# A change to a kernel

A Trainium2 kernel in raw Bass. Each change is traced through the code before it is run; then its result is given, and at the end why.

## The inputs

From the reference program:

~~~python
D_MODEL = 1024
BATCH = 1
SEQ = 256
DEPTH = 2
D_MIX = D_MODEL
CONV_CH = D_MIX // 2
SGU_CH = D_MIX - CONV_CH
CONV_GROUPS = 8
SGU_HEADS = 4
SGU_HEAD_DIM = SGU_CH // SGU_HEADS
CONV_WIDTH = 31
CHUNK = 128
D_IN = 2 * CONV_CH + 2 * SGU_CH
D_FF = 2816
N_EXPERTS = 8
TOP_K = 2
N_DENSE = (DEPTH + 1) // 2
N_MOE = DEPTH // 2
EPS = 1e-6
DEPTH_2 = 1
N_META = 16
BLOCK = 128
PAD = BLOCK - N_META
HEAD_DIM = 64
SB_HEADS = 8
SB_WIDTH = SB_HEADS * HEAD_DIM
SWA_Q_HEADS = 16
SWA_KV_HEADS = 2
SWA_GROUP = SWA_Q_HEADS // SWA_KV_HEADS
SWA_WIDTH = SWA_Q_HEADS * HEAD_DIM
SWA_KV_WIDTH = SWA_KV_HEADS * HEAD_DIM
WINDOW = 128
ROPE_THETA = 10000.0
RMS_EPS = 1e-6
SPLITS = (SB_WIDTH, SB_WIDTH, SB_WIDTH, SWA_WIDTH, SWA_KV_WIDTH, SWA_KV_WIDTH, SB_WIDTH, SWA_WIDTH, D_MODEL, D_MODEL)
IN_COLS = sum(SPLITS)
_drawn_inputs = setup_inputs
def setup_inputs(seed=0):
    out = dict(first_inputs(seed))
    for name, value in second_inputs(seed + 1).items():
        if name != "x":
            out[name + "_2"] = value
    return out
def setup_inputs(seed=0):
    import zlib
    import numpy as np
    out = dict(_drawn_inputs(seed))
    spreads = {}
    factors = {'conv_nb': 3.478,
     'sgu_nb': 3.863,
     'norm_gain_2': 7.977,
     'attn_sinks_2': 8.0,
     'final_norm_gain_2': 2.707}
    for name, (base, spread) in spreads.items():
        noise = np.random.default_rng([zlib.crc32(name.encode()), seed]).standard_normal(out[name].shape)
        drawn = base * np.exp(spread * noise) if base else spread * noise
        out[name] = __import__('jax').numpy.asarray(drawn.astype(out[name].dtype))
    for name, factor in factors.items():
        out[name] = (out[name] * factor).astype(out[name].dtype)
    return out
~~~

## The kernel

This version passes the check below. Parts that the changes do not touch are left out, as marked.

~~~python
import numpy as np
import concourse.bass as bass
from concourse import mybir
F32 = mybir.dt.float32
F32R = mybir.dt.float32r
BF16 = mybir.dt.bfloat16
I32 = mybir.dt.int32
ALU = mybir.AluOpType
ACT = mybir.ActivationFunctionType
AX = mybir.AxisListType
P = 128
T = 256
NB = T // P
D = 1024
KT = D // P
# ... lines 16 to 20 left out
FF = 2816
FT = FF // P
NE = 8
EPS = 1e-6
CAP = 96
STRIP = 32
STRIPS, TOKS = P // STRIP, CAP // STRIP
# ... lines 28 to 30 left out
RAWS, SPLITS = 4, 3
RAWSB = 3
SLOT = 3072
MIX_CHUNKS = 12
FFN_CHUNKS = 24
TW = 352
# ... lines 37 to 39 left out
WIDE = (384, 320)
PIECE0 = STRIPS * WIDE[0]
PIECE_TILES = tuple(w // STRIP for w in WIDE)
# ... lines 43 to 48 stand in the diff
BCH_IN, BCH_SB, BCH_SW, BCH_OUT = 25, 2, 4, 4
META = 16
# ... lines 51 to 53 left out
SWW = SWH * HD
KVW = KVH * HD
# ... lines 56 to 60 left out
def constants():
    i = np.arange(P)
    ident = np.eye(P)
# ... lines 64 to 74 left out
    stacked = (i[:, None] % 32 == np.arange(32)[None, :]).astype(float)
    mix = np.concatenate([causal, centre, mean8.reshape(P, -1), spread8.reshape(P, -1), stacked], 1)
    before = (i[:, None] < i[None, :]).astype(float)
# ... lines 78 to 84 stand in the diff
    prev = np.where(i[None, :] > i[:, None], 0.0, NEG)
    meta = np.full((P, P), NEG)
    meta[:, P - META:] = np.where(i[:, None] < P - META + np.arange(META)[None, :], 0.0, NEG)
# ... lines 88 to 94 left out
    parts = [upto, -np.ones((P, P))]
# ... lines 96 to 101 left out
def model_program(nc, a, out):
    at = [((nc.sbuf_base + 63) // 64) * 64]
# ... lines 104 to 106 left out
    def place(name, shape, dt, cursor=None):
        cur = at if cursor is None else cursor
        t = nc.alloc_sbuf_tensor_at(name, list(shape), dt, offset=cur[0])
        cur[0] += nbytes(shape, dt)
        return t
# ... lines 112 to 121 left out
    ering = place("ering", [P, ESLOTS, SLOT], F32, [ring_at])
    over_spare = [ring_at + ESLOTS * SLOT * 4]
# ... lines 124 to 130 stand in the diff
    aside = [nc.alloc_sbuf_tensor_at("aside_y", [P, 1, SLOT], F32, offset=ring_at + ESLOTS * SLOT * 4),
             nc.alloc_sbuf_tensor_at("aside_x", [P, 1, SLOT], F32, offset=at[0])]
# ... lines 133 to 142 left out
    ident, iota = small[:, 0:P], small[:, P:2 * P]
# ... lines 144 to 149 left out
    row_idx = place("row_idx", [P, 2, NB], I32)
    row_gate = place("row_gate", [P, 2, NB], F32)
# ... lines 152 to 158 stand in the diff
    stack_w = place("stack_w", [P, 2, QUADS, STEPS, 32], F32, [R0])
    conv_stack = place("conv_stack", [STEPS, 2 * QUADS, 4, 32], F32, [R0 + 8192])
    cur = [R0 + 8192]
# ... lines 162 to 196 left out
    cur = [R0]
    hT_hi = place("hT_hi", [P, FT, T], F32R, cur)
    hT_lo = place("hT_lo", [P, FT, T], F32R, cur)
    h = place("h", [P, NB, 4 * TW], F32, cur)
    assert cur[0] <= nc.sbuf_usable_end, cur
# ... lines 202 to 208 stand in the diff
    assert cur[0] <= nc.sbuf_usable_end, cur
    cur = [R0 + 33792]
    xg = place("xg", [P, D], F32, cur)
    eo = place("eo", [P, TOKS, DOWN_N], F32, cur)
    assert cur[0] <= nc.sbuf_usable_end, cur
    xs = nc.dram_tensor("xs", (ITEMS * CAP + P - CAP, D), F32, kind="Internal").ap()
    ys = nc.dram_tensor("ys", (ITEMS * CAP, D), F32, kind="Internal").ap()
# ... lines 216 to 226 stand in the diff
    assert cur[0] <= nc.sbuf_usable_end
    cur = [R0 + 22528]
# ... lines 229 to 235 left out
    chosen_b = place("chosen_b", [P, NB, NE], BF16, cur)
    total = place("total", [P, NB], F32, cur)
# ... lines 238 to 249 stand in the diff
    dest = place("dest", [P, NB, NE], F32, cur)
    same = place("same", [P, NB, NE], F32, cur)
# ... lines 252 to 261 left out
    cur = [R0]
# ... lines 263 to 292 left out
    cur = [R0]
# ... lines 294 to 299 left out
    ps = nc.alloc_psum_tensor("ps", [P, 8, 512], F32)
# ... lines 301 to 307 left out
    e_landed = w_landed + [sem(f"e_landed{s}") for s in range(RAWS, ESLOTS)]
    hi_made, lo_made, w_used = sem("hi_made"), sem("lo_made"), sem("w_used")
# ... lines 310 to 312 left out
    aside_landed, ASIDE_BEFORE = x_landed, 16
# ... lines 314 to 321 left out
    acc_ready, x_made = sem("acc_ready"), sem("x_made")
# ... lines 323 to 345 left out
    chosen_made, places_ready, routed = sem("chosen_made"), sem("places_ready"), sem("routed")
    route_hi, route_lo = sem("route_hi"), sem("route_lo")
    pick_made, rows_made = sem("pick_made"), sem("rows_made")
    g0_filled, g0_freed = sem("g0_filled"), sem("g0_freed")
    zero_landed, xs_landed, xg_landed = sem("zero_landed"), sem("xs_landed"), sem("xg_landed")
    eo_made, eo_landed, moe_added = sem("eo_made"), sem("eo_landed"), sem("moe_added")
# ... lines 352 to 354 left out
    e_ready, esilu_made, emult_made, et_made = sem("e_ready"), sem("esilu_made"), sem("emult_made"), sem("et_made")
# ... lines 356 to 390 left out
    def down_rows(e, piece):
# ... lines 392 to 423 stand in the diff
        else:
            t, piece = DOWN_TILES[j - 16], (j - 16) // 4
# ... lines 426 to 432 stand in the diff
        return ring[:, s, 0:rows * width].rearrange("p (t n) -> p t n", t=rows)
    def load(sp, c, src):
        if c >= RAWS:
            sp.wait_ge(lo_made, c - RAWS + 1)
        rows, width = src.shape[1], src.shape[2]
        sp.dma_start(slot_view(raw, c % RAWS, rows, width), src).then_inc(w_landed[c % RAWS], 16)
    def make_high(act, c):
        act.wait_ge(w_landed[c % RAWS], 16 * (c // RAWS + 1))
        if c >= SPLITS:
            act.wait_ge(w_used, c - SPLITS + 1)
        n = words(c)
        nc.scalar.activation(high[:, c % SPLITS, 0:n], raw[:, c % RAWS, 0:n], ACT.Copy).then_inc(hi_made, 1)
    def make_low(dve, c):
        dve.wait_ge(hi_made, c + 1)
        n = words(c)
        nc.vector.tensor_tensor(low[:, c % SPLITS, 0:n], raw[:, c % RAWS, 0:n], f(high[:, c % SPLITS, 0:n]),
                                ALU.subtract).then_inc(lo_made, 1)
# ... lines 450 to 456 left out
    def half_by_half(hT, lT, tiles, s, acc_of, b, starts=False):
        wh, wl = (slot_view(r, s, len(tiles), D) for r in (high, low))
        for half in range(2):
# ... lines 460 to 463 left out
            if half == 0:
                mm.then_inc(acc_ready, 1)
        return mm
    def row_product(hT, lT, tiles, s, acc_of, blocks, first, last, rings=None, done=None):
# ... lines 468 to 486 left out
    LAST_BANKS = ((2, 3, 4, 5), (0, 1, 6, 7))
# ... lines 488 to 493 stand in the diff
    m_hi_made, m_lo_made = sem("m_hi_made"), sem("m_lo_made")
# ... lines 495 to 510 left out
        first = 2 * P + 2 * HD * n + HD * which
# ... lines 512 to 529 left out
        first = c if c in COLUMN else c - 1
        rows = slice(0, 4 * P) if c == first else slice(4 * P, 8 * P)
# ... lines 532 to 581 left out
    def second_scalar(act, n_items, prepare, norm_std, xt_high, finish):
        steps = [0]
        def step(ins):
            steps[0] += 1
            ins.then_inc(act_steps, 1)
            act.wait_ge(act_steps, steps[0])
# ... lines 588 to 594 left out
        def read(n, b, func=ACT.Copy):
# ... lines 596 to 599 left out
            if n in pair:
                target = pair[n]().rearrange("p t n -> p (t n)")
# ... lines 602 to 676 left out
        finish(n_items, last=True)
# ... lines 678 to 785 left out
        part = rden[:, 0, 0:2]
# ... lines 787 to 1022 left out
        def wide(c, rows=4, width=W2):
# ... lines 1024 to 1046 left out
        def block(c, b, rows=4, width=W2):
# ... lines 1048 to 1244 left out
        def branch_chunk(c, tiles, hT, lT, banks, first, done=None):
# ... lines 1246 to 1366 left out
    with nc.Block() as block:
        @block.sync
        def _(sp):
# ... lines 1370 to 1373 left out
            for l in range(2):
                for j in range(MIX_CHUNKS):
                    load(sp, c, mixer_source(l, j))
                    if c == 0:
                        sp.dma_start(xm[:, :], a["meta_tokens_2"]).then_inc(meta_landed, 16)
                        sp.dma_start(gain_m[:, :], a["norm_gain_2"][0:1, :].to_broadcast([META, D])).then_inc(meta_landed, 16)
                    c += 1
                if l == 0:
                    for j in range(FFN_CHUNKS):
                        load(sp, c, ffn_source(j))
                        c += 1
                        if 4 <= j < 4 + ITEMS:
                            zero = a["c_zero"][0:1, :].to_broadcast([CAP, D])
                            sp.dma_start(xs_rows[j - 4, :, :], zero).then_inc(zero_landed, 16)
                            sp.dma_start(ys_rows[j - 4, :, :], zero).then_inc(zero_landed, 16)
# ... lines 1389 to 1395 stand in the diff
                    sp.wait_ge(tp_freed, FREED * i)
                first = (i + 1) * CAP
                sp.dma_start(xg[:, :], xs[first:first + P, :] if isinstance(i, int) else xs[bass.ds(first, P), :]).then_inc(xg_landed, 16)
            def load_item(i, e, last=False):
# ... lines 1400 to 1410 stand in the diff
                if j < RAWS:
                    sp.wait_ge(lo_made, MOE0 - RAWS + j + 1)
                elif j < ESLOTS:
                    sp.wait_ge(w_used, MOE0 - SPLITS + (1, 2, 3, 1)[j - RAWS])
                elif j == ESLOTS:
# ... lines 1416 to 1437 stand in the diff
            def load_gain(n, src):
                pool.wait_ge(xn_made, 4 * n if n < 5 else STREAM + NB)
                pool.dma_start(gain[:, :], src.to_broadcast([P, D])).then_inc(gain_landed[1], 16)
            def load_mix(l):
# ... lines 1442 to 1455 left out
                pool.dma_start(sgu_g[:, :], a["sgu_ng"][l:l + 1, :].to_broadcast([P, CC])).then_inc(sgu_landed, 16)
                pool.dma_start(sgu_o[:, :], a["sgu_nb"][l:l + 1, :].to_broadcast([P, CC])).then_inc(sgu_landed, 16)
# ... lines 1458 to 1516 left out
        def _(act):
# ... lines 1518 to 1535 left out
            def xt_high(tn, b, banks=(4, 5, 6, 7)):
                target = yT_hi if tn >= 4 else xT_hi
# ... lines 1538 to 1548 left out
            def mixer(l):
# ... lines 1550 to 1595 left out
                for n in range(NB * SH):
                    act.wait_ge(vnorm_ready, l + 1)
                    b, hh = n // SH, n % SH
                    part = v[:, b, hh * P:hh * P + P]
# ... lines 1600 to 1646 left out
            nc.scalar.activation(meta_s[:, 1:2], meta_s[:, 0:1], ACT.Sqrt, bias=eps[0:META, 0:1], scale=1.0 / D).then_inc(meta_act, 1)
# ... lines 1648 to 1653 left out
            def dense_silu(q):
                for b in range(NB):
                    act.wait_ge(w_used, MIX_CHUNKS + 2 * q + 1)
                    if q >= 4:
                        act.wait_ge(ht_filled, dense_free(q))
                    nc.scalar.activation(h[:, b, (q % 4) * TW:(q % 4) * TW + TW], ps[:, b, :][:, 0:TW], ACT.Silu).then_inc(silu_made, 1)
            def dense_hidden_high(m):
                act.wait_ge(ht_filled, m + 1)
                nc.scalar.activation(hT_hi[:, 2 * m:2 * m + 2, :], ps[:, TP[m % 2], :].rearrange("p (t n) -> p t n", t=2),
                                     ACT.Copy).then_inc(ht_hi, 1)
# ... lines 1664 to 1673 left out
            nc.scalar.activation(router_hi[:, :, :], router[:, :, :], ACT.Copy).then_inc(route_hi, 1)
# ... lines 1675 to 1677 left out
            norm(3)
# ... lines 1679 to 1712 stand in the diff
            with act.If(last > NE - 1):
# ... lines 1714 to 1720 stand in the diff
            made = [0]
# ... lines 1722 to 1726 left out
            def step(ins):
                steps[0] += 1
                ins.then_inc(dve_steps, 1)
                dve.wait_ge(dve_steps, steps[0])
# ... lines 1731 to 1769 left out
            def add_output(n, b):
                for half in range(2):
                    part = x[:, b, half * 512:half * 512 + 512]
# ... lines 1773 to 1792 left out
            def mixer(l):
# ... lines 1794 to 1877 left out
                for b in range(NB):
                    dve.wait_ge(sp_filled, 2 * l + b + 1)
                    dve.wait_ge(u_made, 2 * l + b + 1)
                    for hh in range(SH):
                        part = u[:, b, hh * P:hh * P + P]
# ... lines 1883 to 1917 left out
            for j in range(FFN_CHUNKS):
                low_upto(c0 + min(j + 2, FFN_CHUNKS))
                if j < 16 and j % 2 == 1:
                    q = j // 2
                    for b in range(NB):
                        dve.wait_ge(w_used, MIX_CHUNKS + 2 * q + 2)
                        dve.wait_ge(silu_made, 2 * q + b + 1)
                        part = h[:, b, (q % 4) * TW:(q % 4) * TW + TW]
                        nc.vector.tensor_tensor(part, part, ps[:, 2 + b, 0:TW], ALU.mult).then_inc(mult_made, 1)
                for m in DENSE_AFTER.get(j, ()):
                    dve.wait_ge(ht_hi, m + 1)
                    nc.vector.tensor_tensor(hT_lo[:, 2 * m:2 * m + 2, :], ps[:, TP[m % 2], :].rearrange("p (t n) -> p t n", t=2),
                                            f(hT_hi[:, 2 * m:2 * m + 2, :]), ALU.subtract).then_inc(ht_lo, 1)
            add_and_norm(1)
            dve.wait_ge(route_hi, 1)
            nc.vector.tensor_tensor(router_lo[:, :, :], router[:, :, :], f(router_hi[:, :, :]), ALU.subtract).then_inc(route_lo, 1)
# ... lines 1934 to 1948 left out
            nc.vector.tensor_scalar(chosen_b[:, :, :], rank[:, :, :], 1.5, None, ALU.is_lt).then_inc(chosen_made, 1)
            nc.vector.tensor_scalar(chosen[:, :, :], rank[:, :, :], 1.5, None, ALU.is_lt).then_inc(chosen_made, 1)
            step(nc.vector.tensor_reduce(top[:, :], logit[:, :, :], AX.X, ALU.max))
            nc.vector.tensor_tensor(share[:, :, :], logit[:, :, :],
                                    top[:, :].rearrange("p (b o) -> p b o", o=1).to_broadcast([P, NB, NE]),
                                    ALU.subtract).then_inc(logit_made, 1)
# ... lines 1955 to 1959 left out
            def add_rows(n):
                r, b = n // NB, n % NB
                dve.wait_ge(y_landed, 16 * (n + 1))
                if r:
# ... lines 1964 to 1994 stand in the diff
                    return
                dve.wait_ge(w_used, chunk(i, 15) + 1)
                dve.wait_ge(xg_landed, 16 * (i + 1))
                for t in range(TOKS):
                    for s in range(STRIPS):
                        rows = xg[STRIP * t:STRIP * t + STRIP, DOWN_N * s:DOWN_N * s + DOWN_N]
                        nc.vector.transpose(xe[STRIP * s:STRIP * s + STRIP, :, STRIP * t:STRIP * t + STRIP],
                                            rows.rearrange("p (c k) -> p k c", k=KT)).then_inc(tp_freed, 1)
            def turn_tokens(t, rows, count):
                nc.vector.transpose(xe[:, :, STRIP * t:STRIP * t + STRIP], rows.rearrange("p (c k) -> p k c", k=KT)).then_inc(count, 1)
# ... lines 2005 to 2016 stand in the diff
            step(nc.vector.reciprocal(total[:, :], total[:, :]))
            step(nc.vector.tensor_tensor(share[:, :, :], share[:, :, :],
                                         total[:, :].rearrange("p (b o) -> p b o", o=1).to_broadcast([P, NB, NE]), ALU.mult))
            def experts(row):
# ... lines 2021 to 2036 stand in the diff
            step(nc.vector.tensor_tensor(dest[:, :, :], dest[:, :, :], experts(shift[:, :]), ALU.add))
# ... lines 2038 to 2048 left out
            for k in range(EXTRA):
                step(nc.vector.tensor_scalar(dots[:, k, :], crowd_end[:, :], float(k), None, ALU.is_gt))
                step(nc.vector.scalar_tensor_tensor(which[:, k, :], crowd_at[:, :], float(k), dots[:, k, :], ALU.is_le, ALU.mult))
# ... lines 2052 to 2061 stand in the diff
                    nc.vector.tensor_scalar(pick_last[:, t, b, :].rearrange("p (s k) -> p s k", s=STRIPS),
# ... lines 2063 to 2070 stand in the diff
            n_items = last + 1
            with dve.If(last > NE - 1):
# ... lines 2073 to 2076 left out
            def add_last_item():
                dve.wait_ge(y_added, 2 * NB)
                for b in range(NB):
                    dve.wait_ge(last_filled, b + 1)
                    for half in range(2):
                        part = x[:, b, half * 512:half * 512 + 512].rearrange("p (s n) -> p s n", s=2)
                        first = LAST_BANKS[b][2 * half]
                        nc.vector.scalar_tensor_tensor(part, ps[:, first:first + 2, 0:DOWN_N], row_gate[:, 1, b:b + 1], part,
                                                       ALU.mult, ALU.add).then_inc(moe_added, 1)
# ... lines 2086 to 2089 left out
        def _(pe):
# ... lines 2091 to 2105 left out
            def mixer(l):
# ... lines 2107 to 2142 left out
                def by_token(j):
# ... lines 2144 to 2146 left out
                    for b in range(NB):
                        for k in range(4):
                            kt = 4 * kh + k
# ... lines 2150 to 2282 left out
            for j in range(16):
                q, up = j // 2, j % 2
# ... lines 2285 to 2387 left out
            def gather(t):
                for b in range(NB):
                    for s in range(STRIPS):
                        mm = nc.tensor.matmul(ps[STRIP * s:STRIP * s + STRIP, GATHER_BANKS[t], 0:DOWN_N], pick[:, b, STRIP * t:STRIP * t + STRIP],
# ... lines 2392 to 2466 stand in the diff
                pe.wait_ge(routed, 1)
                last_of.append(pe.value_load(plan[0:1, LAST_COL:LAST_COL + 1], min_val=NE - 1, max_val=ITEMS - 1))
            pe.wait_ge(pick_made, 2)
# ... lines 2470 to 2486 left out
            nc.switch_bb("pe_last_item", parent=here)
# ... lines 2488 to 2500 stand in the diff
        "norm_ffn", "ffn_wg", "ffn_wu", "ffn_wd", "moe_router", "moe_wg", "moe_wu", "moe_wd", "norm_final",
# ... lines 2502 to 2517 left out
~~~

## The check

Each version is built for the chip and then run in the instruction-level simulator with its race detector on. The run must end, and the outputs must be finite and agree with the reference within bounds. A version can fail by a data race, a semaphore race, a deadlock, NaN or inf, wrong values, a read of memory that it has not written, or a refusal by the build. The simulator fills memory that was never written with NaN and refuses most reads of bytes that still belong to an earlier tile.

## Change 1, to the kernel above

~~~diff
--- before.py
+++ after.py
@@ -43,6 +43,9 @@
 ESLOTS = 8
 DOWN_N = D // STRIPS
 LAST_COL = 7
+ORDER_COL = 8
+SMALL_ITEM, SMALL_TOKS = 1, 2
+RING2 = 10
 LAYER_CHUNKS = MIX_CHUNKS + FFN_CHUNKS
 MOE0 = LAYER_CHUNKS + MIX_CHUNKS
 SLOTB = 2048
@@ -78,7 +81,8 @@
     e = np.arange(NE)
     earlier = np.tile((e[None, :] < e[:, None]).astype(float).reshape(1, -1), (P, 1))
     masks_b = np.where(np.concatenate([before, np.ones((P, P))], 1) > 0, 0x3F80, 0).astype(np.uint16).view(np.float32)
-    route = np.concatenate([masks_b, earlier.astype(np.float32), np.tile(e[None, :], (P, 1)).astype(np.float32)], 1)
+    behind = np.where(e == 0, -1e5, e)
+    route = np.concatenate([masks_b, earlier.astype(np.float32)] + [np.tile(r[None, :], (P, 1)).astype(np.float32) for r in (e, behind)], 1)
     upto = -(i[:, None] >= i[None, :]).astype(float)
     sbmask = np.where(i[:, None] < i[None, :], 0.0, NEG)
     own = np.where(i[None, :] <= i[:, None], 0.0, NEG)
@@ -124,7 +128,7 @@
     y_first = place("y_first", [P, NB, D], F32, over_spare)
     y_second = place("y_second", [P, NB, D], F32, over_spare)
     xe = place("xe", [P, KT, CAP], F32, over_spare)
-    drop = place("drop", [P, TOKS, NB, P], F32, over_spare)
+    drop = place("drop", [P, SMALL_TOKS, NB, P], F32, over_spare)
     assert over_spare[0] <= ring_end
     x = place("x", [P, NB, D], F32)
     over_xT = [at[0]]
@@ -152,7 +156,7 @@
     turn = place("turn", [P, 1], F32)
     last_place = place("last_place", [P, 1 + NB], F32)
     unused = place("unused", [P, 24], F32)
-    plan = place("plan", [P, 8], I32)
+    plan = place("plan", [P, 2 * 8], I32)
     R0 = (at[0] + 127) // 128 * 128
     assert R0 + 56320 <= nc.sbuf_usable_end, (R0, nc.sbuf_usable_end)
     xn = nc.alloc_sbuf_tensor_at("xn", [P, NB, D], F32, offset=R0)
@@ -202,7 +206,7 @@
     cur = [R0]
     eT = place("eT", [P, FT, CAP], F32, cur)
     eh = [place(f"eh{piece}", [P, TOKS, WIDE[0]], F32, cur) for piece in range(2)]
-    pick_last = place("pick_last", [P, TOKS, NB, P], F32, cur)
+    pick_last = place("pick_last", [P, SMALL_TOKS, NB, P], F32, cur)
     assert cur[0] <= R0 + 22528, cur
     cur = [R0 + 33792]
     pick = place("pick", [P, NB, CAP], F32, cur)
@@ -216,11 +220,11 @@
     xs_rows, ys_rows = (t[0:ITEMS * CAP, :].rearrange("(i p) n -> i p n", p=CAP) for t in (xs, ys))
     ys_v = ys.rearrange("(i t k) (s n) -> i s k t n", t=TOKS, k=STRIP, s=STRIPS)
     cur = [nc.sbuf_usable_end // 32 * 32 - 2112]
-    croute = place("croute", [P, P + NE * NE + NE], F32, cur)
+    croute = place("croute", [P, P + NE * NE + 2 * NE], F32, cur)
     count_masks = croute[:, 0:P].bitcast(BF16)
     before_b, ones_b = count_masks[:, 0:P], count_masks[:, P:2 * P]
     earlier = croute[:, P:P + NE * NE].rearrange("p (a b) -> p a b", a=NE)
-    number = croute[:, P + NE * NE:]
+    number, tie_break = (croute[:, P + NE * NE + NE * n:P + NE * NE + NE * (n + 1)] for n in range(2))
     router = place("router", [P, KT, NE], F32, cur)
     router_both = place("router_both", [P, KT, 2 * NE], F32R, cur)
     router_hi, router_lo = router_both[:, :, 0:NE], router_both[:, :, NE:2 * NE]
@@ -238,12 +242,16 @@
     place_in = place("place_in", [P, NB, NE], F32, cur)
     crowd = place("crowd", [P, NE], F32, cur)
     crowd2 = place("crowd2", [P, NE], F32, cur)
+    count, crowd_key, crowd_rank, spared, base_item = (place(n, [P, NE], F32, cur) for n in (
+        "count", "crowd_key", "crowd_rank", "spared", "base_item"))
+    moved = place("moved", [P, NB, NE], F32, cur)
+    order = place("order", [P, NE, NE], F32, cur)
     crowds = place("crowds", [P, NE, NE], F32, cur)
     crowd_end = place("crowd_end", [P, NE], F32, cur)
     crowd_at = place("crowd_at", [P, NE], F32, cur)
     block_of = place("block_of", [P, NE], F32, cur)
     which = place("which", [P, EXTRA, NE], F32, cur)
-    planf = place("planf", [P, 8], F32, cur)
+    planf = place("planf", [P, 2 * 8], F32, cur)
     dots = place("dots", [P, EXTRA, NE], F32, cur)
     over = place("over", [P, NB, NE], F32, cur)
     shift = place("shift", [P, NE], F32, cur)
@@ -392,32 +400,31 @@
         rows = slice(0, PIECE0) if piece == 0 else slice(PIECE0, FF)
         return wd_v[e, rows, :].rearrange("(p t) n -> p t n", t=PIECE_TILES[piece])
     DOWN_TILES = ((0, 1, 2), (3, 4, 5), (6, 7, 8), (9, 10, 11), (12, 13, 14), (15, 16, 17), (18, 19), (20, 21))
-    LEAD = ESLOTS + 2
+    LEAD = RING2
     def is_first(i):
         return isinstance(i, int) and i == 0
-    def home(first, j):
-        if not first or j < ESLOTS:
+    def in_ten(i):
+        return isinstance(i, int) and i < 2
+    def home(i, j):
+        if not in_ten(i):
             return ering, j % ESLOTS
-        if j < LEAD:
-            return aside[j - ESLOTS], 0
-        return ering, (j - LEAD) % ESLOTS
-    def landing(first, j):
-        if first and ESLOTS <= j < LEAD:
-            return aside_landed[j - ESLOTS]
-        return e_landed[home(first, j)[1]]
+        h = (FFN_CHUNKS * i + j) % RING2
+        return (ering, h) if h < ESLOTS else (aside[h - ESLOTS], 0)
+    def landing(i, j):
+        h = (FFN_CHUNKS * i + j) % RING2 if in_ten(i) else j % ESLOTS
+        return e_landed[h] if h < ESLOTS else aside_landed[h - ESLOTS]
     def landed(i, j):
-        first = is_first(i)
-        if first and ESLOTS <= j < LEAD:
-            return ASIDE_BEFORE + 16
-        s = home(first, j)[1]
+        if in_ten(i):
+            g = FFN_CHUNKS * i + j
+            h = g % RING2
+            before = ASIDE_BEFORE if h >= ESLOTS else 16 * MOE0 // RAWS if h < RAWS else 0
+            return before + 16 * (g // RING2 + 1)
+        s = j % ESLOTS
         before = 16 * MOE0 // RAWS if s < RAWS else 0
-        if first:
-            return before + 16 * (1 if j < ESLOTS else (j - LEAD) // ESLOTS + 2)
-        if s >= ESLOTS - 2:
-            before -= 16
-        return before + 16 * (j // ESLOTS + 1) + i * (16 * (FFN_CHUNKS // ESLOTS))
-    def load_expert(sp, first, e, j):
-        ring, s = home(first, j)
+        before += 16 * len(range(s, 2 * FFN_CHUNKS, RING2))
+        return before + 16 * (j // ESLOTS + 1) + (i - 2) * (16 * (FFN_CHUNKS // ESLOTS))
+    def load_expert(sp, i, e, j):
+        ring, s = home(i, j)
         if j < 16:
             target = slot_view(ring, s, 1, FF)
             source = (wg_v, wu_v)[j // 8][e, :, j % 8:j % 8 + 1, :]
@@ -426,7 +433,7 @@
             target = slot_view(ring, s, len(t), D)
             first_tile = t[0] - piece * PIECE_TILES[0]
             source = down_rows(e, piece)[:, first_tile:first_tile + len(t), :]
-        sp.dma_start(target, source).then_inc(landing(first, j), 16)
+        sp.dma_start(target, source).then_inc(landing(i, j), 16)
     def chunk(i, j):
         return MOE0 + FFN_CHUNKS * i + j
     def slot_view(ring, s, rows, width, kt=None):
@@ -488,6 +495,11 @@
     PARTS = 2 * TOKS
     FREED, MULTS, TURNS = STRIPS * TOKS, 6, 6
     Y_ISSUE = (2, 7, 12, 16)
+    def tokens_of(i, last=False):
+        return SMALL_TOKS if last or isinstance(i, int) and i == SMALL_ITEM else TOKS
+    def parts(i, last=False):
+        toks = tokens_of(i, last)
+        return [(TOKS * piece + t, piece, t, TOKS - t if t == toks - 1 else 1) for piece in range(2) for t in range(toks)]
     NORMS = 7
     meta_landed, meta_act, meta_made = sem("meta_landed"), sem("meta_act"), sem("meta_made")
     mt_filled, mt_split = sem("mt_filled"), sem("mt_split")
@@ -1389,7 +1401,7 @@
                         if j == 4 + ITEMS:
                             sp.dma_start(xs[ITEMS * CAP:, :], a["c_zero"][0:1, :].to_broadcast([P - CAP, D])).then_inc(zero_landed, 16)
             def load_tokens(i):
-                if isinstance(i, int):
+                if is_first(i):
                     sp.wait_ge(xs_landed, 16 * 2 * NB)
                     sp.wait_ge(g0_filled, 3)
                 else:
@@ -1400,11 +1412,11 @@
                 for j in range(FFN_CHUNKS):
                     if j == 12 and not last:
                         load_tokens(i)
-                    after = j - ESLOTS + 1
-                    if isinstance(i, int) and j < ESLOTS - 2:
-                        after += 2
-                    sp.wait_ge(w_used, chunk(i, after))
-                    load_expert(sp, False, e, j)
+                    sp.wait_ge(w_used, chunk(i, j - (RING2 if in_ten(i) else ESLOTS) + 1))
+                    load_expert(sp, i, e, j)
+            def expert_of(i):
+                at = slice(ORDER_COL + i, ORDER_COL + i + 1) if isinstance(i, int) else bass.ds(i + ORDER_COL, 1)
+                return sp.value_load(plan[0:1, at], min_val=0, max_val=NE - 1)
             for j in range(FFN_CHUNKS):
                 if j == 22:
                     load_tokens(0)
@@ -1416,22 +1428,20 @@
                     sp.wait_ge(w_used, MOE0 - SPLITS + 2)
                 elif j < LEAD:
                     sp.wait_ge(logits_ready, 1)
-                elif j < LEAD + ESLOTS:
+                else:
                     sp.wait_ge(w_used, chunk(0, j - LEAD + 1))
-                else:
-                    sp.wait_ge(w_used, chunk(0, j - ESLOTS + 1))
-                load_expert(sp, True, 0, j)
-            load_item(1, 1)
+                load_expert(sp, 0, 0, j)
+            sp.wait_ge(routed, 1)
+            load_item(1, expert_of(1))
             with sp.Fori(2, NE - 1) as i:
-                load_item(i, i)
-            sp.wait_ge(routed, 1)
+                load_item(i, expert_of(i))
             last = sp.value_load(plan[0:1, LAST_COL:LAST_COL + 1], min_val=NE - 1, max_val=ITEMS - 1)
             with sp.If(last > NE - 1):
                 with sp.Fori(NE - 1, ITEMS - 1) as i:
                     with sp.If(i < last):
                         e = sp.value_load(plan[0:1, bass.ds(i - (NE - 1), 1)], min_val=0, max_val=NE - 1)
                         load_item(i, e)
-            load_item(last, NE - 1, last=True)
+            load_item(last, expert_of(NE - 1), last=True)
             second_loads(sp, last + 1)
         @block.gpsimd
         def _(pool):
@@ -1679,34 +1689,40 @@
             prepare(ACT.Exp)
             act.wait_ge(logit_made, 1)
             nc.scalar.activation(share[:, :, :], share[:, :, :], ACT.Exp).then_inc(expo_made, 1)
-            def item(i):
-                if not isinstance(i, int):
+            def item(i, last=False):
+                if not is_first(i):
                     finish(i)
-                for piece in range(2):
-                    for t in range(TOKS):
-                        n = TOKS * piece + t
-                        if n < PARTS - 1:
-                            act.wait_ge(e_ready, 2 * (PARTS - 1) * i + n + 1)
-                        else:
-                            act.wait_ge(w_used, chunk(i, 7) + 1)
-                        nc.scalar.activation(eh[piece][:, t, 0:WIDE[piece]], ps[:, n, 0:WIDE[piece]], ACT.Silu).then_inc(esilu_made, 1)
+                for n, piece, t, amount in parts(i, last):
+                    if (n, piece) != parts(i, last)[-1][0:2]:
+                        act.wait_ge(e_ready, 2 * (PARTS - 1) * i + n + 1)
+                    else:
+                        act.wait_ge(w_used, chunk(i, 7) + 1)
+                    nc.scalar.activation(eh[piece][:, t, 0:WIDE[piece]], ps[:, n, 0:WIDE[piece]], ACT.Silu).then_inc(esilu_made, amount)
             def finish(i, last=False):
                 if last:
-                    act.wait_ge(acc_ready, 7)
+                    for t in range(SMALL_TOKS):
+                        if t == 0:
+                            act.wait_ge(acc_ready, 7)
+                            act.wait_ge(eo_landed, 16 * STRIPS * i)
+                        else:
+                            act.wait_ge(w_used, chunk(i, 0))
+                        nc.scalar.activation(eo[:, t, :], ps[:, 6 + t, 0:DOWN_N], ACT.Copy).then_inc(eo_made, 1)
+                    return
+                act.wait_ge(w_used, chunk(i, 0))
+                act.wait_ge(eo_landed, 16 * STRIPS * i)
+                toks = tokens_of(i - 1) if isinstance(i, int) else TOKS
+                if toks == SMALL_TOKS:
+                    nc.scalar.activation(eo[:, 0:SMALL_TOKS, :], ps[:, 6:8, 0:DOWN_N], ACT.Copy).then_inc(eo_made, 2)
                 else:
-                    act.wait_ge(w_used, chunk(i, 0))
-                act.wait_ge(eo_landed, 16 * STRIPS * i)
-                nc.scalar.activation(eo[:, 0:2, :], ps[:, 6, :].rearrange("p (t n) -> p t n", t=2), ACT.Copy).then_inc(eo_made, 1)
-                if last:
-                    act.wait_ge(w_used, chunk(i, 0))
-                nc.scalar.activation(eo[:, 2, :], ps[:, 7, 0:DOWN_N], ACT.Copy).then_inc(eo_made, 1)
-                if not last:
-                    act.wait_ge(eo_made, 2 * i)
-                    for s in range(STRIPS):
-                        act.dma_start(ys_v[i - 1, s, :, :, :], eo[STRIP * s:STRIP * s + STRIP, :, :]).then_inc(eo_landed, 16)
+                    nc.scalar.activation(eo[:, 0:2, :], ps[:, 6, :].rearrange("p (t n) -> p t n", t=2), ACT.Copy).then_inc(eo_made, 1)
+                    nc.scalar.activation(eo[:, 2, :], ps[:, 7, 0:DOWN_N], ACT.Copy).then_inc(eo_made, 1)
+                act.wait_ge(eo_made, 2 * i)
+                for s in range(STRIPS):
+                    act.dma_start(ys_v[i - 1, s, :, 0:toks, :], eo[STRIP * s:STRIP * s + STRIP, 0:toks, :]).then_inc(eo_landed, 16)
             act.wait_ge(zero_landed, 16 * (2 * ITEMS + 1))
-            item(0)
-            with act.Fori(1, NE - 1) as i:
+            for i in range(SMALL_ITEM + 2):
+                item(i)
+            with act.Fori(SMALL_ITEM + 2, NE - 1) as i:
                 item(i)
             act.wait_ge(routed, 1)
             last = act.value_load(plan[0:1, LAST_COL:LAST_COL + 1], min_val=NE - 1, max_val=ITEMS - 1)
@@ -1714,7 +1730,7 @@
                 with act.Fori(NE - 1, ITEMS - 1) as i:
                     with act.If(i < last):
                         item(i)
-            item(last)
+            item(last, last=True)
             second_scalar(act, last + 1, prepare, norm_std, xt_high, finish)
         @block.vector
         def _(dve):
@@ -1964,31 +1980,32 @@
                     dve.wait_ge(y_added, b + 1)
                 nc.vector.scalar_tensor_tensor(x[:, b, :], (y_first, y_second)[r][:, b, :], row_gate[:, r, b:b + 1], x[:, b, :],
                                                ALU.mult, ALU.add).then_inc(y_added, 1)
-            def hidden(i, piece):
+            def hidden(i, piece, last):
                 first, tiles = piece * PIECE_TILES[0], PIECE_TILES[piece]
-                for t in range(TOKS):
-                    n = TOKS * piece + t
-                    if n < PARTS - 1:
+                every = parts(i, last)
+                for n, of, t, amount in every:
+                    if of != piece:
+                        continue
+                    if n != every[-1][0]:
                         dve.wait_ge(e_ready, 2 * (PARTS - 1) * i + PARTS - 1 + n + 1)
                     else:
                         dve.wait_ge(w_used, chunk(i, 15) + 1)
                     part = eh[piece][:, t, 0:WIDE[piece]]
-                    nc.vector.tensor_tensor(part, part, ps[:, n, 0:WIDE[piece]], ALU.mult).then_inc(emult_made, 1)
+                    nc.vector.tensor_tensor(part, part, ps[:, n, 0:WIDE[piece]], ALU.mult).then_inc(emult_made, amount)
                     dve.wait_ge(emult_made, MULTS * i + n + 1)
                     nc.vector.transpose(eT[:, first:first + tiles, STRIP * t:STRIP * t + STRIP],
-                                        eh[piece][:, t, 0:WIDE[piece]].rearrange("p (q b) -> p b q", q=STRIP)).then_inc(et_made, 1)
+                                        eh[piece][:, t, 0:WIDE[piece]].rearrange("p (q b) -> p b q", q=STRIP)).then_inc(et_made, amount)
             def item(i, last=False):
-                first = isinstance(i, int)
+                first = is_first(i)
                 if last:
                     add_rows(0)
                     add_rows(1)
                 if first:
                     dve.wait_ge(xs_landed, 16 * 2 * NB)
                     dve.wait_ge(g0_filled, 4)
-                    nc.vector.tensor_copy(drop[:, 0:2, :, :].rearrange("p t b n -> p (t b n)"), ps[:, 6, :]).then_inc(g0_freed, 1)
-                    nc.vector.tensor_copy(drop[:, 2, :, :].rearrange("p b n -> p (b n)"), ps[:, 7, 0:NB * P]).then_inc(g0_freed, 1)
-                hidden(i, 0)
-                hidden(i, 1)
+                    nc.vector.tensor_copy(drop[:, :, :, :].rearrange("p t b n -> p (t b n)"), ps[:, 6, :]).then_inc(g0_freed, 1)
+                hidden(i, 0, last)
+                hidden(i, 1, last)
                 if last:
                     add_rows(2)
                     add_rows(3)
@@ -2005,12 +2022,10 @@
             for b in range(NB):
                 nc.vector.tensor_scalar(pick[:, b, :], iota[:, 0:CAP], place_in[:, b, 0:1], None, ALU.is_equal).then_inc(pick_made, 1)
             counts = ps[:, 1, NB * NE:(NB + 1) * NE]
-            nc.vector.tensor_scalar(crowd2[:, :], counts, 2 * CAP + 0.5, None, ALU.is_gt)
-            step(nc.vector.tensor_scalar(crowd[:, :], counts, CAP + 0.5, None, ALU.is_gt))
+            step(nc.vector.tensor_copy(count[:, :], counts))
             for t in range(TOKS):
                 dve.wait_ge(g0_filled, t + 1)
                 turn_tokens(t, ps[:, GATHER_BANKS[t], 0:DOWN_N], g0_freed)
-            step(nc.vector.tensor_tensor(crowd[:, :], crowd[:, :], crowd2[:, :], ALU.add))
             dve.wait_ge(expo_made, 1)
             step(nc.vector.tensor_tensor(share[:, :, :], share[:, :, :], chosen[:, :, :], ALU.mult))
             step(nc.vector.tensor_reduce(total[:, :], share[:, :, :], AX.X, ALU.add))
@@ -2021,16 +2036,34 @@
                 return row.rearrange("p (o e) -> p o e", o=1).to_broadcast([P, NB, NE])
             def tokens(column):
                 return column.rearrange("p (b o) -> p b o", o=1).to_broadcast([P, NB, NE])
-            step(nc.vector.tensor_tensor(crowds[:, :, :], crowd[:, :].rearrange("p (o e) -> p o e", o=1).to_broadcast([P, NE, NE]),
-                                         earlier, ALU.mult))
+            grid = [P, NE, NE]
+            def by_row(row):
+                return row.rearrange("p (e o) -> p e o", o=1).to_broadcast(grid)
+            def by_column(row):
+                return row.rearrange("p (o e) -> p o e", o=1).to_broadcast(grid)
+            step(nc.vector.scalar_tensor_tensor(crowd_key[:, :], count[:, :], float(NE), tie_break, ALU.mult, ALU.add))
+            step(nc.vector.tensor_tensor(crowds[:, :, :], by_row(crowd_key[:, :]), by_column(crowd_key[:, :]), ALU.is_gt))
+            step(nc.vector.tensor_reduce(crowd_rank[:, :], crowds[:, :, :], AX.X, ALU.add))
+            step(nc.vector.tensor_scalar(spared[:, :], crowd_rank[:, :], 2.5, float(STRIP), ALU.is_lt, ALU.mult))
+            step(nc.vector.scalar_tensor_tensor(spared[:, :], crowd_rank[:, :], 0.5, spared[:, :], ALU.is_gt, ALU.mult))
+            step(nc.vector.tensor_tensor(count[:, :], count[:, :], spared[:, :], ALU.add))
+            step(nc.vector.tensor_scalar(crowd2[:, :], count[:, :], 2 * CAP + 0.5, None, ALU.is_gt))
+            step(nc.vector.scalar_tensor_tensor(crowd[:, :], count[:, :], CAP + 0.5, crowd2[:, :], ALU.is_gt, ALU.add))
+            step(nc.vector.tensor_tensor(crowds[:, :, :], by_column(crowd[:, :]), earlier, ALU.mult))
             step(nc.vector.tensor_reduce(crowd_at[:, :], crowds[:, :, :], AX.X, ALU.add))
             total_of = planf[:, LAST_COL:LAST_COL + 1]
             step(nc.vector.tensor_reduce(total_of, crowd[:, :], AX.X, ALU.add))
-            step(nc.vector.tensor_scalar(dots[:, 0, :], number, float(NE) - 1.5, total_of, ALU.is_gt, ALU.mult))
-            step(nc.vector.tensor_tensor(block_of[:, :], dots[:, 0, :], number, ALU.add))
+            step(nc.vector.tensor_scalar(total_of, total_of, float(NE - 1), None, ALU.add))
+            step(nc.vector.scalar_tensor_tensor(crowd2[:, :], crowd_rank[:, :], 0.5, crowd_rank[:, :], ALU.is_gt, ALU.subtract))
+            step(nc.vector.tensor_scalar(dots[:, 0, :], crowd_rank[:, :], 1.0, total_of, ALU.is_equal, ALU.mult))
+            step(nc.vector.tensor_tensor(block_of[:, :], dots[:, 0, :], crowd2[:, :], ALU.subtract))
+            step(nc.vector.tensor_scalar(dots[:, 0, :], crowd_rank[:, :], 1.0, float(NE - 1), ALU.is_equal, ALU.mult))
+            step(nc.vector.tensor_tensor(base_item[:, :], dots[:, 0, :], crowd2[:, :], ALU.subtract))
             step(nc.vector.tensor_tensor(shift[:, :], crowd_at[:, :], block_of[:, :], ALU.subtract))
             step(nc.vector.tensor_scalar(shift[:, :], shift[:, :], float(CAP), float(CAP * (NE - 2)), ALU.mult, ALU.add))
-            step(nc.vector.tensor_scalar(over[:, :, :], place_in[:, :, :], CAP - 0.5, None, ALU.is_gt))
+            step(nc.vector.tensor_tensor(shift[:, :], shift[:, :], spared[:, :], ALU.add))
+            step(nc.vector.tensor_tensor(moved[:, :, :], place_in[:, :, :], experts(spared[:, :]), ALU.add))
+            step(nc.vector.tensor_scalar(over[:, :, :], moved[:, :, :], CAP - 0.5, None, ALU.is_gt))
             step(nc.vector.tensor_tensor(dest[:, :, :], over[:, :, :], experts(shift[:, :]), ALU.mult))
             step(nc.vector.tensor_tensor(dest[:, :, :], dest[:, :, :], place_in[:, :, :], ALU.add))
             step(nc.vector.tensor_scalar(shift[:, :], block_of[:, :], float(CAP), 1.0, ALU.mult, ALU.add))
@@ -2052,10 +2085,12 @@
                 step(nc.vector.tensor_tensor_reduce(out=dots[:, k, :], in0=which[:, k, :], in1=number, scale=1.0, scalar=0.0,
                                                     op0=ALU.mult, op1=ALU.add, accum_out=planf[:, k:k + 1]))
             step(nc.vector.memset(planf[:, EXTRA:LAST_COL], 0.0))
-            step(nc.vector.tensor_scalar(total_of, total_of, float(NE - 1), None, ALU.add))
+            step(nc.vector.tensor_tensor(order[:, :, :], by_row(number), by_column(base_item[:, :]), ALU.is_equal))
+            step(nc.vector.tensor_tensor(order[:, :, :], order[:, :, :], by_column(number), ALU.mult))
+            step(nc.vector.tensor_reduce(planf[:, ORDER_COL:], order[:, :, :], AX.X, ALU.add))
             step(nc.vector.tensor_scalar(last_place[:, 0:1], total_of, float(CAP), None, ALU.mult))
             nc.vector.tensor_copy(plan[:, :], planf[:, :]).then_inc(routed, 1)
-            for t in range(TOKS):
+            for t in range(SMALL_TOKS):
                 step(nc.vector.tensor_scalar(last_place[:, 1:], row_of[:, 1, :], last_place[:, 0:1], -float(STRIP * t),
                                              ALU.subtract, ALU.add))
                 for b in range(NB):
@@ -2063,8 +2098,9 @@
                                             iota[:, 0:STRIP].rearrange("p (o k) -> p o k", o=1).to_broadcast([P, STRIPS, STRIP]),
                                             last_place[:, 1 + b:2 + b], None, ALU.is_equal).then_inc(pick_made, 1)
                 dve.wait_ge(pick_made, 2 + NB * (t + 1))
-            item(0)
-            with dve.Fori(1, NE - 1) as i:
+            for i in range(SMALL_ITEM + 1):
+                item(i)
+            with dve.Fori(SMALL_ITEM + 1, NE - 1) as i:
                 item(i)
             dve.wait_ge(routed, 1)
             last = dve.value_load(plan[0:1, LAST_COL:LAST_COL + 1], min_val=NE - 1, max_val=ITEMS - 1)
@@ -2392,75 +2428,73 @@
                                               xn[:, b, DOWN_N * s:DOWN_N * s + DOWN_N], start=b == 0, stop=b == 1, skip_group_check=True)
                 mm.then_inc(g0_filled, 1)
             def turn_last_places():
-                pe.wait_ge(pick_made, 2 + TOKS * NB)
-                for t in range(TOKS):
+                pe.wait_ge(pick_made, 2 + SMALL_TOKS * NB)
+                for t in range(SMALL_TOKS):
                     for b in range(NB):
-                        first = (2 * (t % 2) + b) * P
-                        mm = nc.tensor.transpose(ps[:, 6 + t // 2, first:first + P], pick_last[:, t, b, :], ident)
+                        first = (2 * t + b) * P
+                        mm = nc.tensor.transpose(ps[:, 6, first:first + P], pick_last[:, t, b, :], ident)
                 mm.then_inc(g0_filled, 1)
             def by_strips(out_of, tokens, columns_of, begins, ends):
                 for s in range(STRIPS):
                     rows = slice(STRIP * s, STRIP * s + STRIP)
                     mm = nc.tensor.matmul(out_of(rows), tokens, columns_of(s), start=begins, stop=ends, skip_group_check=True)
                 return mm
-            def gate_or_up(i, j):
+            def gate_or_up(i, j, last):
                 first, up, kt = is_first(i), j // 8, j % 8
-                ring, slot = home(first, j)
-                for piece in range(2):
+                ring, slot = home(i, j)
+                every = parts(i, last)
+                for n, piece, t, amount in every:
                     width, at_col = WIDE[piece], piece * PIECE0
-                    for t in range(TOKS):
-                        n = TOKS * piece + t
-                        if first and j == 0 and piece == 0:
-                            pe.wait_ge(g0_freed, t + 1)
-                        if up and kt == 0:
-                            pe.wait_ge(esilu_made, PARTS * i + n + 1)
-                        mm = by_strips(lambda rows: ps[rows, n, 0:width], xe[:, kt, STRIP * t:STRIP * t + STRIP],
-                                       lambda s: ring[:, slot, at_col + width * s:at_col + width * (s + 1)],
-                                       kt == 0, kt == KT - 1)
-                        if kt == KT - 1 and n < PARTS - 1:
-                            mm.then_inc(e_ready, 1)
+                    if first and j == 0 and piece == 0:
+                        pe.wait_ge(g0_freed, t + 1)
+                    if up and kt == 0:
+                        pe.wait_ge(esilu_made, PARTS * i + n + 1)
+                    mm = by_strips(lambda rows: ps[rows, n, 0:width], xe[:, kt, STRIP * t:STRIP * t + STRIP],
+                                   lambda s: ring[:, slot, at_col + width * s:at_col + width * (s + 1)],
+                                   kt == 0, kt == KT - 1)
+                    if kt == KT - 1 and n != every[-1][0]:
+                        mm.then_inc(e_ready, amount if piece == 0 else PARTS - 1 - n)
                 return mm
-            def down(j, first, t, n, tile):
-                w = slot_view(*home(first, j), len(DOWN_TILES[j - 16]), D)
-                at_col = t % 2 * DOWN_N
-                return by_strips(lambda rows: ps[rows, 6 + t // 2, at_col:at_col + DOWN_N], eT[:, tile, STRIP * t:STRIP * t + STRIP],
-                                 lambda s: w[:, n, DOWN_N * s:DOWN_N * s + DOWN_N], tile == 0 and t != 1, tile == FT - 1)
+            def down(i, j, toks, t, n, tile):
+                w = slot_view(*home(i, j), len(DOWN_TILES[j - 16]), D)
+                bank, at_col = (6 + t // 2, t % 2 * DOWN_N) if toks == TOKS else (6 + t, 0)
+                return by_strips(lambda rows: ps[rows, bank, at_col:at_col + DOWN_N], eT[:, tile, STRIP * t:STRIP * t + STRIP],
+                                 lambda s: w[:, n, DOWN_N * s:DOWN_N * s + DOWN_N], tile == 0 and at_col == 0, tile == FT - 1)
             def item(i, last=False):
-                first = is_first(i)
+                first, toks = is_first(i), tokens_of(i, last)
                 for j in range(16):
                     if j == 0 and not first:
                         pe.wait_ge(tp_freed, FREED * i)
                     if j == 12 and first:
                         read_last()
-                    pe.wait_ge(landing(first, j), landed(i, j))
-                    gate_or_up(i, j).then_inc(w_used, 1)
+                    pe.wait_ge(landing(i, j), landed(i, j))
+                    gate_or_up(i, j, last).then_inc(w_used, 1)
                     if j == 8 and first:
                         turn_last_places()
                 for j in range(16, FFN_CHUNKS):
                     if j == 16 and first:
-                        pe.wait_ge(g0_freed, TOKS + 2)
+                        pe.wait_ge(g0_freed, TOKS + 1)
                     elif j == 16:
                         pe.wait_ge(eo_made, 2 * i)
                     if j == 20:
                         pe.wait_ge(et_made, TURNS * i + 6)
-                    pe.wait_ge(landing(first, j), landed(i, j))
+                    pe.wait_ge(landing(i, j), landed(i, j))
                     if j == 16:
-                        for t in range(TOKS):
+                        for t in range(toks):
                             pe.wait_ge(et_made, TURNS * i + t + 1)
                             for n, tile in enumerate(DOWN_TILES[0]):
-                                mm = down(j, first, t, n, tile)
+                                mm = down(i, j, toks, t, n, tile)
                         mm.then_inc(w_used, 1)
                         continue
                     if last and j == FFN_CHUNKS - 1:
-                        for t in range(TOKS):
+                        for t in range(toks):
                             for n, tile in enumerate(DOWN_TILES[j - 16]):
-                                mm = down(j, first, t, n, tile)
-                            if t:
-                                mm.then_inc(w_used if t == TOKS - 1 else acc_ready, 1)
+                                mm = down(i, j, toks, t, n, tile)
+                            mm.then_inc(w_used if t == toks - 1 else acc_ready, 1)
                         return
                     for n, tile in enumerate(DOWN_TILES[j - 16]):
-                        for t in range(TOKS):
-                            mm = down(j, first, t, n, tile)
+                        for t in range(toks):
+                            mm = down(i, j, toks, t, n, tile)
                     mm.then_inc(w_used, 1)
             last_of = []
             def read_last():
@@ -2488,13 +2522,13 @@
             item(last, last=True)
             def last_item():
                 for b in range(NB):
-                    for t in range(TOKS):
+                    for t in range(SMALL_TOKS):
                         if b == 0:
-                            pe.wait_ge(eo_made, 2 * last + t // 2 + 1)
+                            pe.wait_ge(eo_made, 2 * last + t + 1)
                         for s in range(STRIPS):
                             rows = slice(STRIP * s, STRIP * s + STRIP)
                             mm = nc.tensor.matmul(ps[:, LAST_BANKS[b][s], 0:DOWN_N], drop[rows, t, b, :], eo[rows, t, :],
-                                                  start=t == 0, stop=t == TOKS - 1)
+                                                  start=t == 0, stop=t == SMALL_TOKS - 1)
                     mm.then_inc(last_filled, 1)
             second_tensor(pe, n_items, norm_transposes, last_item)
 _INS = ["x", "norm_mix", "w_in", "conv_w", "conv_b", "conv_ng", "conv_nb", "sgu_ng", "sgu_nb", "sgu_w", "sgu_b", "w_out",
~~~

### Trace

1. Hunks in order.
- Constants: `ORDER_COL`, `SMALL_ITEM, SMALL_TOKS = 1, 2`, `RING2 = 10`.
- `constants`: `route` gains a row `behind`.
- `drop` and `pick_last` shrink to 2 token groups; `plan` and `planf` grow to 16 columns; `croute` grows by 8 words; new routing tiles `count`, `crowd_key`, `crowd_rank`, `spared`, `base_item`, `moved`, `order`.
- `home`, `landing`, `landed`, `load_expert`: items 0 and 1 use ten slots (`ering` 0..7 and two `aside`), with `e_landed` and `aside_landed`.
- `tokens_of` and `parts`: the list (n, piece, t, amount).
- Sync queue: `load_item`, `expert_of`, waits on `w_used` and `routed`.
- Scalar: `item` and `finish`; `e_ready`, `esilu_made`, `eo_made`, `eo_landed`, banks 0..7.
- Vector: `hidden`, the `drop` copy, `emult_made`, `et_made`, `g0_freed`, the routing arithmetic, two `pick_last` groups.
- Tensor: `turn_last_places` (bank 6), `gate_or_up`, `down`, `item`, `last_item`; `e_ready`, `w_used`, `acc_ready`, `eo_made`.

2. Ten-slot ring: can a load overwrite a slot still in use? Item 0, j = 10 waits for `chunk(0, 1)`, so chunk 0 is done. Item 1, j = 0 (g = 24, slot 4) waits for `chunk(1, -9)` = MOE0 + 15, so chunk g = 14, the former user of slot 4, is done. Item 1, j = 23 (g = 47, slot 7) waits for MOE0 + 38, so g = 37 is done. Item 2, j = 0 waits for `chunk(2, -7)` = MOE0 + 41, so g = 40, the last user of slot 0, is done. The distances close.

3. Landing counts: slot 0 holds g = 0, 10, 20, 30, 40, which is five loads. MOE0 is 48, so the base for slots 0..3 is 192. The wait for g = 40 is 192 + 80. Item 2, j = 0 waits for 192 + 80 + 16, from `len(range(s, 2 * FFN_CHUNKS, RING2))` = 5, and the same length holds for slots 4..7. Each reload follows use of the previous chunk in its slot, so two loads in one slot are never in flight together. The aside slots start from `ASIDE_BEFORE` = 16 and wait for 32, 48, 64, 80. This closes for integer items 0 and 1. The tensor queue's calls of `item` lie in lines left out, so whether item 1 is an integer there is not decided here.

4. Bank 6 for the last-item places: t = 0, 1 and b = 0, 1 give `(2 * t + b) * P` = 0, 128, 256, 384, which fills 512 columns exactly. `drop` holds 2*2*128 = 512 words. `g0_freed` receives three turns and one copy, 4 in all, and the tensor queue waits for `TOKS + 1` = 4. `pick_made` is 2 + 4 and the wait is `2 + SMALL_TOKS * NB` = 6. This closes.

5. `parts` by hand. For a full item, toks = 3: (0,0,0,1), (1,0,1,1), (2,0,2,1), (3,1,0,1), (4,1,1,1), (5,1,2,1). For the small item, toks = 2: (0,0,0,1), (1,0,1,2), (3,1,0,1), (4,1,1,2). `esilu_made` and `emult_made` therefore rise by 6 per item in both cases. The `MULTS * i + n + 1` and `PARTS * i + n + 1` waits are met at their own part: n = 1 needs 2 and gets 3, n = 3 needs 4 and gets 4. These close.

6. `e_ready` for the small item: the line is `mm.then_inc(e_ready, amount if piece == 0 else PARTS - 1 - n)`, guarded by `n != every[-1][0]`. Relative to the item's start, n = 0 gives 1, n = 1 gives 3, n = 3 adds 6 - 1 - 3 = 2 and gives 5, and n = 4 adds nothing. Five per pass matches the `2 * (PARTS - 1) * i` base. The small item is consistent.

7. Does the same line give five for a full item? `every[-1][0]` is 5, so n = 0..4 all increment. n = 0, 1, 2 give 1, 2, 3. n = 3 is in piece 1 and adds `PARTS - 1 - n` = 2, giving 5. n = 4 adds 1, giving 6. The pass yields 6, while the waits assume 5. The suspicion does not close: `amount`, which is 1 for n = 3, is ignored in piece 1.

8. Effect in item 0, gate pass (j = 7). The Scalar queue for n = 4 executes `act.wait_ge(e_ready, 2 * (PARTS - 1) * i + n + 1)`, that is e_ready >= 5. The value 5 is reached when n = 3 finishes in bank 3, before the four strip matmuls of n = 4 into bank 4 are complete. The activation then reads `ps[:, 4, 0:320]` with nothing ordering it after those writes. Its earlier waits concern only parts 0..3. The last matmul of n = 4 raises the count to 6, and nobody waits for that here. The Trainium skill's page "PSUM — Partial Sum Buffer" says that a TensorE write and a ScalarE read on the same bank and quadrant at once raise a collision and that the hardware does not arbitrate.

9. Effect in the up pass. `hidden` on Vector waits for n = 0 on `PARTS - 1 + n + 1` = 6. The gate pass already left 6, so the multiply by `ps[:, 0, 0:384]` may start before the up product has been written to bank 0. The up increments reach 7, 8, 9, 11, while parts 1..3 wait for 7, 8, 9, so each wait is met one part early. Part n = 4 waits for 10, which is met by 11 at n = 3. No other printed wait in `hidden` orders these reads after the matmuls. Item 0 ends at 12 instead of 10, and the surplus carries into item 1. Its gate waits of 11 and 12 for n = 0 and 1 are met before its own work.

10. Could this be a hang instead? The surplus only satisfies waits sooner, so it starves nobody. Could it be a semaphore race? All `e_ready` increments come from TensorE matmuls, whose completion order is program order by the Trainium skill's page "TensorE: Matmul & The Clock Gate". The thresholds are met by the wrong part, deterministically, and the fault is in the memory those waits should protect.

11. Increments of 2: `then_inc(eo_made, 2)` and the `e_ready` amounts exceed one. The Trainium skill's overview states that compute semaphores increment by 1. Whether the builder rejects a 2 is not shown, so a small chance of refusal remains.

12. Output side: the small item copies `ps[:, 6:8, 0:DOWN_N]`, two banks of 256 columns, matching `down` with bank 6 + t and column 0, whose start flag is set for both. `eo_made` rises by 2 per ordinary item and by 1 + 1 in the last, where `last_item` waits for `2 * last + t + 1`. `acc_ready` gets one increment at t = 0, and the count 7 is kept, since previously only t = 1 raised it. This closes.

13. Routing: `count` is copied out of bank 1 and completed through `step` before the first turn raises `g0_freed`, so the expert product in bank 1 cannot overtake it. `planf[:, ORDER_COL:]` has 8 columns for the reduction over `order`, and `plan` is copied after all 16 are written. `spared` and `crowd_rank` are written before they are read, each under `step`. No fault is found here.

14. Weighing: the `e_ready` surplus is arithmetic and holds on every schedule, starting with full item 0. It leaves the Scalar read of bank 4 against TensorE writes, then the Vector read of bank 0, without order. The race detector should report it before any wrong number is compared. A refusal over increments of 2 is only possible. The forecast is a data race in PSUM.

Verdict before the run: it fails with a data race (chance of passing: 4 in 100).

### Result

The version failed with a data race.

~~~text
PsumBankConflict: PSUM bank conflict (core 0): Activation READ(ps) and the earlier PE WRITE(ps) both use PSUM bank 4, partitions 0-31, and nothing orders them: the earlier instruction is PE instruction #2417 and engine Activation is only synchronized with PE instructions through #2416.
Prior Instruction I-6761 :  PE Matmult out=[dt.float32@ps_set+2048:[[4096, 32], [1, 320]]] in=[dt.float32@ering_55_set+23040:[[24576, 128], [1, 320]], dt.float32@xe_58_set+704:[[768, 128], [1, 32]]] start_tensor_calc=False stop_tensor_calc=True tile_size=(128, 32) tile_position=(0, 0) 
Current Instruction I-1792 : ACT Activation wait:S[e_ready]>=5 out=[dt.float32@eh1_116_set+384:[[1152, 128], [1, 320]]] in=[dt.float32@ps_set+2048:[[4096, 128], [1, 320]], 0, 1, 0] func=ActivationFunctionType.Silu  update:S[esilu_made]++1
~~~

## Trying a fix

Step 7 already found the fault. The message names item 0: the Activation waits for `e_ready`>=5 and is ordered only through PE #2416, while #2417 still writes bank 4. Part 3 must add 1 in a full item and 2 in the small one.

~~~diff
--- before.py
+++ after.py
@@ -2454,5 +2454,5 @@
                                    kt == 0, kt == KT - 1)
                     if kt == KT - 1 and n != every[-1][0]:
-                        mm.then_inc(e_ready, amount if piece == 0 else PARTS - 1 - n)
+                        mm.then_inc(e_ready, amount if piece == 0 else PARTS - every[-1][0])
                 return mm
             def down(i, j, toks, t, n, tile):
~~~

`every[-1][0]` is 5 for a full item and 4 for a small one, so piece 1 adds 1 and 1, or 2. Counts after each part become 1, 2, 3, 4, 5 and 1, 3, 5, so every pass ends at five and each wait covers its own part. No space or new wait is added. The remaining risk is a second fault that the race hid, above all in the left-out Tensor loop or the new routing, and it is moderate. Chance of passing: 86 in 100.

The patched version passed the check.

The run confirms that the one changed line clears the race and that the check finds no second fault. The patch cures the fault. It gives up nothing of the change and adds no wait. The patched version was not run on a chip.

## Why change 1 failed

The rule that decides the case, from the message and the PSUM page named in step 8, is that two engines on one bank and quadrant must be ordered. Before the change `mm.then_inc(e_ready, 1)` raised the count once for each part 0 to 4, so every `e_ready` wait met its own part. That page says the chip does not arbitrate: colliding reads mostly return wrong data and the run ends with status 1004. A chip would be exposed too (not run).

The trace in hindsight. Step 7 decided it, and step 8 named the wait, bank and engines that the message prints. Step 9's early Vector reads, with the surplus carried to 12, come from the same line. The patched version has neither, since its full item gives 5 per pass; no run shows those reads failing.

Step 11's doubt about refusal is settled for the builder and simulator: the patched version still has `.then_inc(eo_made, 2)`. The overview's rule that compute semaphores go by 1 stays open for a chip. Step 3 left open whether the tensor queue calls `item` with integer 1; those lines are left out, and the pass suggests that the landing counts agree.

To carry over. When a shortened item pads a shared semaphore with larger increments, list the cumulative values for both the short and the full item, and compare each with the wait of its own part. A formula right for one list can overshoot on the other.
